# A change to a kernel

A Trainium2 kernel in raw Bass. Each change is traced through the code before it is run; then its result is given, and at the end why.

## The inputs

From the reference program:

~~~python
D_MODEL = 1024
BATCH = 1
SEQ = 512
DEPTH = 2
HEAD_DIM = 64
GROUP_HEADS = 4
GROUP_WIDTH = GROUP_HEADS * HEAD_DIM
N_GROUPS = 4
D_MIX = N_GROUPS * GROUP_WIDTH
NSA_HEADS = GROUP_HEADS
GDN_HEADS = GROUP_HEADS
MLSTM_HEADS = GROUP_HEADS
CMP_STRIDE = 16
CMP_BLOCK = 2 * CMP_STRIDE
CMP_HIDDEN = 256
SLC_BLOCK = 64
N_SLC = 16
N_LOCAL_SLC = 2
WINDOW = 512
Q_BLOCK = 128
FORCE = 1e6
N_BUCKETS = 32
MAX_DISTANCE = 128
SC_WIDTH = 3
GDN_CONV = 4
GDN_CHUNK = 64
MLSTM_CHUNK = 64
D_FF = 2816
N_SUBLAYERS = 3
EPS = 1e-6
D_IN = sum(s for _, s in IN_LAYOUT)
D_MIX_2 = D_MODEL
D_SGU = D_MIX_2 // 2
SGU_GROUPS = 4
SGU_GROUP_DIM = D_SGU // SGU_GROUPS
CHUNK = 128
D_ATTN = D_MIX_2 - D_SGU
N_HEADS = 4
HEAD_DIM_2 = D_ATTN // N_HEADS // 2
V_HEAD_DIM = 2 * HEAD_DIM_2
ROT_DIM = HEAD_DIM_2 // 4
ROPE_THETA = 500000.0
CONV_WIDTH = 3
D_IN_2 = 2 * D_SGU + 3 * D_ATTN
_first_inputs = second_inputs
_narrow_inputs = second_inputs
_drawn_inputs = setup_inputs
def setup_inputs(seed=0):
    out = dict(first_inputs(seed))
    for name, value in second_inputs(seed + 1).items():
        if name != "x":
            out[name + "_2"] = value
    return out
def setup_inputs(seed=0):
    import zlib
    import numpy as np
    out = dict(_drawn_inputs(seed))
    spreads = {}
    factors = {'q_norm_g': 8.0,
     'k_norm_g': 8.0,
     'gdn_norm_g': 8.0,
     'mlstm_norm_g': 8.0,
     'mix_norm_g': 2.828,
     'lambda_q1_2': 4.917,
     'lambda_k1_2': 3.483}
    for name, (base, spread) in spreads.items():
        noise = np.random.default_rng([zlib.crc32(name.encode()), seed]).standard_normal(out[name].shape)
        drawn = base * np.exp(spread * noise) if base else spread * noise
        out[name] = jnp.asarray(drawn.astype(out[name].dtype))
    for name, factor in factors.items():
        out[name] = (out[name] * factor).astype(out[name].dtype)
    return out
~~~

## The kernel

This version passes the check below. Parts that the changes do not touch are left out, as marked.

~~~python
from contextlib import ExitStack
import numpy as np
import concourse.bass as bass
from concourse import mybir
F32 = mybir.dt.float32
F32R = mybir.dt.float32r
I32 = mybir.dt.int32
ALU = mybir.AluOpType
ACT = mybir.ActivationFunctionType
AX = mybir.AxisListType
P = 128
T = 512
TT = T // P
D = 1024
KT = D // P
# ... lines 16 to 18 left out
KH = FT // 2
# ... lines 20 to 56 left out
C_SMB = C_MLS + 1
C_SMA = C_SMB + 1
C_POS = C_SMA + 1
C_END1 = C_POS + 16
V_IN = 0
N_IN2 = 20
V_OUT = V_IN + N_IN2
V_UP = V_OUT + KT
V_DN = V_UP + 2 * FT
E_NORM = 0
E_FIN = E_NORM + 2 * KT
E_SGU = E_FIN + KT
E_SUB = E_SGU + 4
E_LAM = E_SUB + 1
E_LIN = E_LAM + 4
E_CW = E_LIN + 2
E_CB = E_CW + 6 * FT
E_END = E_CB + 2 * FT
QU, QV, QQ, QK_, QA, QY = 0, 4, 8, 12, 16, 20
# ... lines 76 to 85 stand in the diff
PA_Q, PA_KS, PA_KW, PA_KC, PA_VC, PA_VSW, PS, PB_B, PB_C, PB_X = 0, 2, 3, 4, 5, 6, 7, 8, 10, 12
PC_Q, PC_K, PC_V, PC_Z, PD_Q, PD_K, PD_V, PD_O = 14, 16, 18, 20, 22, 24, 26, 28
R_I, R_F, R_AL, R_BE = 32, 64, 68, 96
K_BE, K_GC, K_A, K_M, NCOL = 12, 16, 20, 24, 28
H = 4
HD = 64
NB = 32
NCB = 31
MASKED = -1e30
Y_EARLY = (PA_Q, PA_Q + 1, PB_B, PB_B + 1, PD_O, PD_O + 1)
Y_HIGH = (PA_VSW, PB_C, PB_X, PB_X + 1, PC_V, PC_V + 1)
NE = len(Y_EARLY)
K_EARLY = (0, 1, 2, 3, 6, 7)
K_LATE = (4, 5)
A_BANK = (4, 6)
TURN_BANK = (0, 1, 4, 5)
KQ_BANK = (6, 7, 2, 3)
PARTS = {"turned": (0, 6), "first_state": (6, 12), "u1": (12, 15), "s1": (15, 18), "u2": (18, 21), "s2": (21, 24),
         "u3": (24, 30), "last": (30, 42), "normed": (42, 48)}
# ... lines 105 to 113 left out
SEAM_W = (2, 0, 1, 2)
# ... lines 115 to 131 left out
    at = {}
# ... lines 133 to 200 left out
    at = {}
# ... lines 202 to 242 left out
HALVES = (slice(0, W2), slice(W2, T))
# ... lines 244 to 247 left out
FIRST_COUNTS = {"w_in0": 688, "w_in1": 688, "w_hi": 86, "w_lo": 86, "w_used": 86, "sil": 4, "g_mul": 4, "g_hi": 44,
# ... lines 249 to 263 left out
SECOND_COUNTS = {"w_in0": 704, "w_in1": 704, "w_hi": 88, "w_lo": 88, "w_used": 88, "sil": 22, "g_mul": 22, "g_hi": 22,
# ... lines 265 to 395 left out
def build(nc, a, out):
    ctx = ExitStack()
    with ctx:
# ... lines 399 to 416 left out
        wR = [place(f"wR{i}", [P, KH, P]) for i in range(2)]
# ... lines 418 to 432 left out
        W3 = ((wH[0], wL[0]), (wH[1], wL[1]), third)
# ... lines 434 to 463 left out
        def pmv(name, tile, shape, dt=F32):
            return place(name, shape, dt, at=o_g + int(tile * TB))
# ... lines 466 to 557 left out
        CFC = place("CFC", [P, TT, H], at=o_s + 1984)
        V6 = pmv("V6", 26, [P, TT, P])
        LL = [pmv(f"LL{i}", 34 + 4 * i, [P, H, T]) for i in range(2)]
        PTR = [pmv(f"PTR{i}", PD_Q + i, [P, T]) for i in range(4)]
        YA = pmv("YA", 42, [P, TT, H * HD])
        YT = pmv("YT", 27, [P, H, HD])
        YQ = pmv("YQ", PD_Q, [P, TT, H * HD])
        o_bm = o_cst_end["bm"]
        COS = place("COS", [P, T], at=o_bm)
        SIN = place("SIN", [P, T], at=o_bm + TB)
        CMASK = place("CMASK", [P, T], at=o_bm + 2 * TB)
        WS = place("WS", [P, 4, P], at=o_bm + 3 * TB)
        BS = place("BS", [P, 4, P], at=o_cst_end["cb"])
        POSI = place("POSI", [P, T], I32, at=o_misc - 4 * TB)
        ANG = hf[:, 0, :]
        TRN = hf[:, 1, :]
        VG = [pmv(f"VG{g}", 36 + g, [P, TT, P]) for g in range(4)]
        SQ2 = [(hf, xn)[g // 2][:, g % 2, :] for g in range(4)]
        LG = [pmv(f"LG{i}", 24 + 2 * i, [P, 2, T]) for i in range(2)]
# ... lines 577 to 582 stand in the diff
        YD = pmv("YD", 28, [P, TT, 4 * P])
        YDQ = pmv("YDQ", 32, [P, TT, 4 * P])
        MX2 = place("MX2", [P, 2, 2], at=o_s)
        NX2 = place("NX2", [P, 2, 2], at=o_s + 32)
        SM2 = place("SM2", [P, 2, 2], at=o_s + 64)
        RC2 = place("RC2", [P, 4, 2], at=o_s + 96)
        RT2 = place("RT2", [P, 2, 1], at=o_s + 128)
        LQ = place("LQ", [P, 2], at=o_s + 160)
        LE = place("LE", [P, 2], at=o_s + 192)
        NL = place("NL", [P, 1], at=o_s + 224)
        HR2 = place("HR2", [P, TT, 4], at=o_s + 256)
        XG = [htv(f"XG{m}", m, [P, T]) for m in range(KT)]
        RT = acc[:, :, :].rearrange("p a b -> p (a b)")
        ident = cst[:, X_ID:X_ID + P]
        ones = cst[:, X_ONE:X_ONE + P]
        heads = cst[:, X_BO:X_BO + P]
        causal = cst[:, X_CM:X_CM + P]
        causalT = cst[:, X_CMT:X_CMT + P]
        tri = cst[:, X_TRI:X_TRI + P]
# ... lines 602 to 611 left out
        S = Names()
# ... lines 613 to 620 left out
        S.const_in = sem("const_in", False)
        S.x_in = sem("x_in", False)
        S.x_turned = sem("x_turned", False)
        S.x_copied = sem("x_copied", False)
        S.tab_in = sem("tab_in", False)
        S.tab_set = sem("tab_set", False)
        S.bias_ps = sem("bias_ps", False)
        S.bias_sb = sem("bias_sb", False)
        S.bias_out = sem("bias_out", False)
        S.skew_in = sem("skew_in", False)
        S.bm_ps = sem("bm_ps", False)
        S.bm_set = sem("bm_set", False)
        S.cb_set = sem("cb_set", False)
        S.fin = sem("fin", False)
        S.stored = sem("stored", False)
        S.pos_in = sem("pos_in", False)
        S.trig_v = sem("trig_v", False)
        S.trig_a = sem("trig_a", False)
        S.flat = sem("flat", False)
        S.cond = sem("cond", False)
        S.sq0 = sem("sq0")
        S.sq0_used = sem("sq0_used", False)
        S.ada0_done = sem("ada0_done", False)
        S.w_in0 = sem("w_in0")
        S.w_in1 = sem("w_in1")
        S.w_hi = sem("w_hi")
        S.w_lo = sem("w_lo")
        S.w_used = sem("w_used")
        S.sil = sem("sil")
        S.g_mul = sem("g_mul")
        S.g_hi = sem("g_hi")
        S.g_lo = sem("g_lo")
        S.x_new = sem("x_new")
        S.x_mid = sem("x_mid")
        S.x_part = sem("x_part")
        S.r_in0 = sem("r_in0")
        S.r_in1 = sem("r_in1")
        S.r_in = [S.r_in0, S.r_in1]
        S.q_sum = sem("q_sum")
        S.q_hi = sem("q_hi")
        S.q_lo = sem("q_lo")
        S.q_p = sem("q_p")
        S.q_c = sem("q_c")
        S.q_v = sem("q_v")
        S.q_s = sem("q_s")
        S.t_s = sem("t_s")
        S.t_hi = sem("t_hi")
        S.t_lo = sem("t_lo")
        S.t_d = sem("t_d")
        S.c_zero = sem("c_zero")
        S.o_used = sem("o_used")
        S.x_half = sem("x_half")
        S.par_in = sem("par_in", False)
        S.ada_in0 = sem("ada_in0")
        S.ada_in1 = sem("ada_in1")
        S.ada_in2 = sem("ada_in2")
        S.ada_in3 = sem("ada_in3")
        S.ada_sum = sem("ada_sum")
        S.ada_done = sem("ada_done")
        S.mod_set = sem("mod_set")
        S.pool = sem("pool")
        S.sumsq = sem("sumsq")
        S.ms = sem("ms")
        S.ln = sem("ln")
        S.rstd = sem("rstd")
        S.last_sq = sem("last_sq")
        S.half_ps = sem("half_ps")
        S.hf = sem("hf")
        S.h_hi = sem("h_hi")
        S.h_lo = sem("h_lo")
        S.mixc_in0 = sem("mixc_in0")
        S.mixc_in1 = sem("mixc_in1")
        S.mixc_in2 = sem("mixc_in2")
        S.mixc_in3 = sem("mixc_in3")
        S.pm = sem("pm")
        S.cv = sem("cv")
        S.conv_silu = sem("conv_silu")
        S.g_sig = sem("g_sig")
        S.sm_v = sem("sm_v")
        S.sm_a = sem("sm_a")
        S.ar_ps = sem("ar_ps")
        S.colp = sem("colp")
        S.b_pool = sem("b_pool")
        S.b_cv = sem("b_cv")
        S.b_ss = sem("b_ss")
        S.b_rs = sem("b_rs")
        S.n_sq = sem("n_sq")
        S.n_ss = sem("n_ss")
        S.n_rs = sem("n_rs")
        S.n_out = sem("n_out")
        S.n_swap = sem("n_swap")
        S.d_nmp = sem("d_nmp")
        S.d_nm = sem("d_nm")
        S.d_vt = sem("d_vt")
        S.d_vd = sem("d_vd")
        S.d_one = sem("d_one")
        S.d_s = sem("d_s")
        S.d_wd = sem("d_wd")
        S.d_wt = sem("d_wt")
        S.d_nd = sem("d_nd")
        S.d_post = sem("d_post")
        S.d_sv = sem("d_sv")
        S.o_sq = sem("o_sq")
        S.o_v = sem("o_v")
        S.o_rs = sem("o_rs")
        S.o_t = sem("o_t")
        S.c_kt = sem("c_kt")
        S.c_v1 = sem("c_v1")
        S.c_vt = sem("c_vt")
        S.c_a = sem("c_a")
        S.c_bp = sem("c_bp")
        S.c_gp = sem("c_gp")
        S.c_grp = sem("c_grp")
        S.c_v2 = sem("c_v2")
        S.c_kk = sem("c_kk")
        S.c_kq = sem("c_kq")
        S.c_qd = sem("c_qd")
        S.c_xt = sem("c_xt")
        S.c_nk = sem("c_nk")
        S.c_z = sem("c_z")
        S.c_zc = sem("c_zc")
        S.c_xz = sem("c_xz")
        S.c_xu = sem("c_xu")
        S.c_zp = sem("c_zp")
        S.c_pu = sem("c_pu")
        S.c_u = sem("c_u")
        S.c_uc = sem("c_uc")
        S.c_w = sem("c_w")
        S.c_wc = sem("c_wc")
        S.c_wp = sem("c_wp")
        S.c_vn = sem("c_vn")
        S.c_o = sem("c_o")
        S.c_od = sem("c_od")
        S.c_sp = sem("c_sp")
        S.c_st = sem("c_st")
        S.a_x2 = sem("a_x2")
        S.a_x2h = sem("a_x2h")
        S.a_x2l = sem("a_x2l")
        S.a_v = sem("a_v")
        S.a_v6 = sem("a_v6")
        S.a_yc = sem("a_yc")
        S.a_exp = sem("a_exp")
        S.a_cmp = sem("a_cmp")
        S.a_cv = sem("a_cv")
        S.a_s = sem("a_s")
        S.a_l = sem("a_l")
        S.a_nm = sem("a_nm")
        S.a_e = sem("a_e")
        S.a_t = sem("a_t")
        S.a_tc = sem("a_tc")
        S.a_pv = sem("a_pv")
        S.a_yv = sem("a_yv")
        S.y_hi = sem("y_hi")
        S.y_lo = sem("y_lo")
        S.w_in = [S.w_in0, S.w_in1]
        S.ws_in = S.ada_in0
        S.bs_in = S.ada_in1
        S.ws_set = S.b_pool
        S.lam_v = S.b_cv
        S.lam_ps = S.b_ss
        S.lam_e = S.b_rs
        S.gelu = S.conv_silu
        S.rot_ps = S.c_kt
# ... lines 784 to 798 left out
        S.s_diff = S.a_cv
# ... lines 800 to 815 left out
        def at(s, n):
            return base[s.num] + n
# ... lines 818 to 821 left out
        def _(sp):
# ... lines 823 to 836 left out
            def unit(u, src, tiles, n, first=False):
                if not first:
                    sp.wait_ge(S.w_lo, at(S.w_lo, u - 1))
                sp.dma_start(wR[n][:, 0:tiles, :], src).then_inc(S.w_in[n], 16)
# ... lines 841 to 858 left out
            def ffn(f, ubase, udn, l, w13, wq, w2, n, c, c_end):
# ... lines 860 to 885 left out
                for half, (q0, q1) in enumerate(((0, Q_A - 1), (Q_A, NQ - 1))):
# ... lines 887 to 896 left out
                    sp.dma_start(wR[1][:, :, :], w2[l, KT * half + 1]).then_inc(S.w_in[1], 16)
# ... lines 898 to 950 left out
            def layer2(l):
# ... lines 952 to 955 left out
                stream(V_IN, N_IN2, a["w_in2"], l, KT)
                stream(V_OUT, KT, a["w_out2"], l, KT)
                stream(V_UP, 2 * FT, a["w_up"], l, KT)
# ... lines 959 to 970 left out
        def _(act):
            def hi(u, count, tiles, n, first=False):
# ... lines 973 to 975 left out
                act.activation(wH[n][:, 0:tiles, :], wR[n][:, 0:tiles, :], ACT.Copy).then_inc(S.w_hi, 1)
            def hi_in(p, tiles):
                act.wait_ge(S.w_in[p % 2], at(S.w_in[p % 2], 16 * ((U_IN + p) // 2 + 1)))
                act.wait_ge(S.w_used, at(S.w_used, U_IN + freed(p) + 1))
                high = (wH[0], wH[1], third[0])[buffer(p)]
                act.activation(high[:, 0:tiles, :], wR[p % 2][:, 0:tiles, :], ACT.Copy).then_inc(S.w_hi, 1)
            def hi_third(u, tiles=KT):
                act.wait_ge(S.w_in[0], at(S.w_in[0], 16 * (u // 2 + 1)))
                act.activation(third[0][:, 0:tiles, :], wR[0][:, 0:tiles, :], ACT.Copy).then_inc(S.w_hi, 1)
            def hi_seam(u, i, used=None):
                act.wait_ge(S.w_in[i % 2], at(S.w_in[i % 2], 16 * ((u + i) // 2 + 1)))
                if used is not None:
                    act.wait_ge(S.w_used, at(S.w_used, used))
                act.activation(W3[SEAM_W[i]][0][:, 0:KT, :], wR[i % 2][:, 0:KT, :], ACT.Copy).then_inc(S.w_hi, 1)
            def hi_four(u, tiles):
                act.wait_ge(S.w_in[0], at(S.w_in[0], 16 * (u // 2 + 3)))
                act.wait_ge(S.w_used, at(S.w_used, u + 2))
                act.activation(wH[0][:, 0:tiles, :], wR[0][:, 0:tiles, :], ACT.Copy).then_inc(S.w_hi, 1)
            def seam(n, u, xnew, load=True):
# ... lines 995 to 997 left out
                hi_seam(u, 1, u - 1)
# ... lines 999 to 1002 left out
            def sum_high(f, sub, i):
                t = TPART[i]
                act.wait_ge(S.t_s, at(S.t_s, 4 * f + i + 1))
                if t in (0, 3):
                    act.activation(tH[t][:, :, :], tF[t][:, :, :], ACT.Copy).then_inc(S.t_hi, 1)
# ... lines 1008 to 1019 left out
            def group1(f, q):
                raw_in(f, q)
                act.activation(G1[0], RW[kind(q)][:, 0:2 * TT, :], ACT.Copy).then_inc(S.q_hi, 1)
            def single(f, q, n, slot):
                act.activation(slots[slot][0], RW[kind(q)][:, n * TT:(n + 1) * TT, :], ACT.Copy).then_inc(S.q_hi, 1)
            def group2(f, q):
                act.wait_ge(S.q_sum, of(S.q_sum, f, 4, 0, count(4, 0, q) + 2))
                act.activation(G2[0], sA[:, :, :], ACT.Copy).then_inc(S.q_hi, 1)
            def group3(f, q):
                act.wait_ge(S.q_sum, of(S.q_sum, f, 4, 0, count(4, 0, q) + 4))
                act.activation(G3[0], sB[:, :, :], ACT.Copy).then_inc(S.q_hi, 1)
            def keep_p1(f, q):
                after(f, q, 1)
                act.activation(p1s, P_OUT[1], ACT.Copy).then_inc(S.q_c, 1)
            def g_high(f, q):
                tile = q + 2 - (NC if q >= Q_A else 0)
                act.wait_ge(S.q_v, of(S.q_v, f, 7, 1, n_g(q)))
                act.activation(gHc[:, tile, :], gf[:, :], ACT.Copy).then_inc(S.g_hi, 1)
            def down_high(u, j, half):
                act.wait_ge(S.w_in[j % 2], at(S.w_in[j % 2], 16 * ((u + j) // 2 + 1)))
                raw = wR[j % 2] if j else RW[1]
                high = wH[j % 2] if j < KT - 1 else far[0][:, :, :] if half else tail[0]
                act.activation(high, raw[:, 0:KH, :], ACT.Copy).then_inc(S.w_hi, 1)
# ... lines 1043 to 1092 left out
            def ffn(f, sub, ubase, udn, between=None, after=None):
# ... lines 1094 to 1098 left out
                def pair_high(i):
                    act.wait_ge(S.g_mul, at(S.g_mul, 2 * f + i + 1))
                    act.activation(gHc[:, i, :], gf[:, :], ACT.Copy).then_inc(S.g_hi, 1)
                act.preload_act_table(ACT.Silu)
                hi_seam(ubase, 3, ubase + 1)
# ... lines 1104 to 1126 left out
                hi_seam(udn + 2 * KT, 0)
            def plain(ubase, pairs, tiles, next_tiles, ahead=0, between=None):
# ... lines 1129 to 1135 left out
                if next_tiles:
                    hi_seam(ubase + 2 * pairs, 0)
# ... lines 1138 to 1151 left out
            def norm(n, sub, u, xnew, start=False, wide=False):
                for e, c in enumerate(HALVES):
                    if e == 0:
                        last_norm(n, 0)
                    for k in range(KT):
# ... lines 1157 to 1163 left out
                        if e == 0 and k == KT - 2:
                            hi_seam(u, 2, None if start else u)
# ... lines 1166 to 1195 left out
            def softmax_a(n, h):
                i, b = n // 2, n % 2
                if n:
# ... lines 1199 to 1203 left out
                    act.activation(PTR[h][:, 0:w], bank[6 + h % 2][:, 0:w], ACT.Copy).then_inc(S.a_tc, 1)
# ... lines 1205 to 1211 left out
            def step(name, *k):
# ... lines 1213 to 1223 left out
                elif name == "d_scales":
                    h, = k
                    act.wait_ge(S.d_nmp, at(S.d_nmp, h + 1))
                    act.activation(NM[h], bank[SCALE_BANK[h]][:, :], ACT.Copy, scale=-1.0).then_inc(S.d_nm, 1)
# ... lines 1228 to 1231 left out
                elif name == "blocks":
                    act.wait_ge(S.a_x2, at(S.a_x2, 5 * k[0] + 5))
                    act.activation(X2HL[k[0]][:, :, 0:32], X2[:, :, :], ACT.Copy).then_inc(S.a_x2h, 1)
# ... lines 1235 to 1261 left out
                elif name == "c_turn":
                    act.wait_ge(S.a_cmp, at(S.a_cmp, 7))
                    act.activation(PCT[:, :, :], bank[5][:, :].rearrange("p (t c) -> p t c", t=TT), ACT.Copy).then_inc(S.a_exp, 1)
# ... lines 1265 to 1276 left out
            def mix_c():
                for p in range(2):
                    act.wait_ge(S.c_vt, at(S.c_vt, p + 1))
                    act.activation(VTM[p][:, :, :], bank[2 + p][:, :].rearrange("p (t c) -> p t c", t=TT),
                                   ACT.Copy).then_inc(S.c_a, 1)
# ... lines 1282 to 1289 left out
                for t in range(TT):
                    mm = act.activation(YA[:, t, :], YA[:, t, :], ACT.Copy, scale=HR[:, 0, t:t + 1])
# ... lines 1292 to 1295 left out
                for h in range(H):
                    act.wait_ge(S.c_xt, at(S.c_xt, h + 1))
                    act.activation(XX[h][:, :, :], bank[TURN_BANK[h]][:, :].rearrange("p (t c) -> p t c", t=TT),
                                   ACT.Copy).then_inc(S.c_a, 1)
                for k in range(1, 7):
                    for h in range(H):
# ... lines 1302 to 1305 left out
                        act.activation(ZZ[h][r, :, c], bank[h][r, :].rearrange("p (t c) -> p t c", t=TT)[:, :, c],
                                       ACT.Copy).then_inc(S.c_zc, 1)
# ... lines 1308 to 1325 left out
                for p in range(2):
                    act.wait_ge(S.c_w, at(S.c_w, p + 1))
                    act.activation(WW[p][:, :], bank[2 + p][:, :], ACT.Copy).then_inc(S.c_wc, 1)
                def out_high(u, tiles=NE):
                    hi(U_OUT + u, (U_OUT + u) // 2 + 1, tiles, u % 2)
                for t in range(TT):
                    act.wait_ge(S.c_o, at(S.c_o, t + 1))
                    act.activation(OD[:, t, :], bank[5 + t % 2][:, 0:H * HD], ACT.Copy).then_inc(S.c_od, 1)
                    out_high(3 + t)
                head_out(2)
                out_high(7)
                out_high(8, KT)
                for j in range(2):
                    act.wait_ge(S.o_v, at(S.o_v, n_o_y(5 + j)))
                    act.activation(hH[:, j, :], pm[:, PC_Z + j, :], ACT.Copy).then_inc(S.y_hi, 1)
                out_high(9, KT)
            def early_high(i0):
                for i in (i0, i0 + 1):
                    act.activation(YH[i][:, :], pm[:, Y_EARLY[i], :], ACT.Copy).then_inc(S.y_hi, 1)
            def mix_out():
                for m in range(KT - 1):
                    if m == TT - 1:
                        hi_seam(U_UP2, 0)
# ... lines 1349 to 1354 left out
            for k in range(KT):
                act.wait_ge(S.x_turned, k + 1)
                act.activation(xT[:, k, :], bank[k][:, :], ACT.Copy).then_inc(S.x_copied, 1)
# ... lines 1358 to 1367 left out
            act.activation(BROW[:, 0:512], bank[0][0:H, :], ACT.Copy)
            act.activation(BROW[:, 512:640], bank[1][0:H, 0:P], ACT.Copy)
            for b, c, w in ((2, 0, 512), (3, 512, 512), (4, 1024, 32)):
                mm = act.activation(CROW[:, c:c + w], bank[b][0:H, 0:w], ACT.Copy)
# ... lines 1372 to 1374 left out
            for b in range(2):
                hi_seam(0, b)
            def bias_tables():
                for h in range(H):
                    act.wait_ge(S.bm_ps, h + 1)
                    act.activation(bm[:, h, :], bank[4 + h][:, :], ACT.Copy).then_inc(S.bm_set, 1)
# ... lines 1381 to 1401 left out
            def attend(n):
                b = n % 2
                if 2 <= n < 18:
# ... lines 1405 to 1409 left out
                    act.activation(ADT[b][:, 0:w], bank[4][:, 0:w], ACT.Copy).then_inc(S.s_tsb, 1)
# ... lines 1411 to 1419 left out
            def step2(name, *k):
# ... lines 1421 to 1436 left out
                elif name == "v_turn":
                    for g in range(4):
                        act.wait_ge(S.vg_t, at(S.vg_t, g + 1))
                        act.activation(VG[g][:, :, :], bank[2 + g][:, :].rearrange("p (t c) -> p t c", t=TT),
                                       ACT.Copy).then_inc(S.vg_sb, 1)
                elif name == "values":
                    h, = k
                    act.wait_ge(S.va_t, at(S.va_t, h + 1))
                    act.activation(VA[h], bank[7][:, :].rearrange("p (t c) -> p t c", t=TT), ACT.Copy).then_inc(S.va_sb, 1)
# ... lines 1446 to 1448 left out
                    y_root(*k)
                elif name == "y_split":
                    act.wait_ge(S.o_v, at(S.o_v, 3 * k[0] + 3))
                    y_high(k[0])
                elif name == "out_third":
                    out_high(1)
                elif name == "gelu_u":
                    for g in range(3):
                        gelu_u(g)
                elif name == "u_split":
                    for g in range(3):
                        act.wait_ge(S.mix_y, at(S.mix_y, g + 1))
                        y_high(3 + g)
            def y_high(i):
                act.activation(YH2[i], pm[:, Y2_TILES[i], :], ACT.Copy).then_inc(S.y_hi, 1)
            def gelu_u(g):
                act.wait_ge(S.pm, at(S.pm, landed2(QU + g)))
                act.activation(pm[:, QU + g, :], pm[:, QU + g, :], ACT.Gelu_apprx_tanh).then_inc(S.gelu, 1)
# ... lines 1467 to 1473 stand in the diff
            def mixers2():
                hi_seam(V_IN, 3, V_IN + 1)
                steps2(1, 3)
                for p in range(2, N_IN2):
                    for q in range(4):
                        if q == 3 and p < N_IN2 - 1:
                            hi(V_IN + p + 2, (V_IN + p + 2) // 2 + 1, KT, p % 2)
                        steps2(p, q)
                out_high(2)
                gelu_u(3)
                log_exp()
# ... lines 1485 to 1493 stand in the diff
                def last_tap(i, half, b):
                    tile = i + FT * half
                    act.activation(xn[:, half, :], bank[b][:, :], ACT.Identity, bias=par[:, bass.ds(E_CB + tile, 1)],
                                   scale=par[:, bass.ds(E_CW + 3 * tile + 2, 1)]).then_inc(S.f_tap, 1)
                def turn(i, tiles, b=0):
                    if not later(i):
                        hi_seam(ubase, 3, ubase + 1)
                    elif isinstance(i, int) and i == 1:
                        hi_four(ubase, tiles)
                    else:
                        hi_ahead(ubase, i, 0, tiles)
                    act.wait_ge(S.w_used, at(S.w_used, ubase + 2 * i + 1))
                    act.wait_ge(S.g_mul, at(S.g_mul, i))
                    last_tap(i, 0, b)
                    first = isinstance(i, int) and i == 1
                    if first:
                        hi_ahead(ubase, i, 1, tiles)
                    act.wait_ge(S.f_conv, at(S.f_conv, 4 * i + 2))
                    act.activation(sil[:, :], xn[:, 0, :], ACT.Silu).then_inc(S.sil, 1)
                    act.wait_ge(S.w_used, at(S.w_used, ubase + 2 * i + 2))
                    last_tap(i, 1, b + 1)
# ... lines 1515 to 1522 left out
            def layer2(l):
# ... lines 1524 to 1527 left out
                seam(1, V_UP, KT)
                norm(1, 1, V_UP, KT)
                up2(V_UP, KH)
# ... lines 1531 to 1547 left out
        def _(dve):
# ... lines 1549 to 1557 left out
            def lo_third(u, tiles=KT):
                dve.wait_ge(S.w_hi, at(S.w_hi, u + 1))
                dve.tensor_tensor(third[1][:, 0:tiles, :], wR[0][:, 0:tiles, :], third[0][:, 0:tiles, :].bitcast(F32),
                                  ALU.subtract).then_inc(S.w_lo, 1)
            def lo(u, tiles, n):
                dve.wait_ge(S.w_hi, at(S.w_hi, u + 1))
                dve.tensor_tensor(wL[n][:, 0:tiles, :], wR[n][:, 0:tiles, :], wH[n][:, 0:tiles, :].bitcast(F32),
                                  ALU.subtract).then_inc(S.w_lo, 1)
            def lo_in(p, tiles):
                dve.wait_ge(S.w_hi, at(S.w_hi, U_IN + p + 1))
                high, low = ((wH[0], wL[0]), (wH[1], wL[1]), third)[buffer(p)]
                dve.tensor_tensor(low[:, 0:tiles, :], wR[p % 2][:, 0:tiles, :], high[:, 0:tiles, :].bitcast(F32),
# ... lines 1570 to 1631 left out
            def down_low(u, j, half):
                dve.wait_ge(S.w_hi, at(S.w_hi, u + j + 1))
                raw = wR[j % 2] if j else RW[1]
                high, low = (wH[j % 2], wL[j % 2]) if j < KT - 1 else [w[:, :, :] for w in far] if half else tail
                dve.tensor_tensor(low, raw[:, 0:KH, :], high.bitcast(F32), ALU.subtract).then_inc(S.w_lo, 1)
            def chunk(f, sub, q0, q1, u, half, c=None):
                def strassen(q, last):
                    lo, hi = HALVES
# ... lines 1640 to 1643 left out
                    total(f, q, 2, P_OUT[2], p1s, sil[:, lo])
# ... lines 1645 to 1658 left out
                    total(f, q, 7, P_OUT[7], x4s, gf[:, lo])
# ... lines 1660 to 1694 left out
            def ffn(f, sub, n, ubase, udn, gates, ahead, part, rest=None):
# ... lines 1696 to 1703 left out
                lo_seam(ubase, 3)
# ... lines 1705 to 1737 left out
                lo_seam(u + KT, 0)
                ahead()
                add_last(0, 3, sub, part)
                lo_seam(u + KT, 1)
# ... lines 1742 to 1752 left out
            def lo_seam(u, i):
                dve.wait_ge(S.w_hi, at(S.w_hi, u + i + 1))
                high, low = W3[SEAM_W[i]]
                dve.tensor_tensor(low[:, 0:KT, :], wR[i % 2][:, 0:KT, :], high[:, 0:KT, :].bitcast(F32),
                                  ALU.subtract).then_inc(S.w_lo, 1)
            def down(ubase, sub, next_tiles, part, ahead=None, between=None):
                def tile(m, b, tiles):
                    for n in range(2):
                        lo(ubase + 2 * m + 2 + n, tiles, n)
                    dve.wait_ge(S.w_used, at(S.w_used, ubase + 2 * m + 2))
                    add_to_x(m, b, sub)
                def last():
                    if next_tiles:
                        lo_seam(ubase + 2 * KT, 0)
# ... lines 1767 to 1769 left out
                    if next_tiles:
                        lo_seam(ubase + 2 * KT, 1)
# ... lines 1772 to 1782 left out
            def project_in(ubase, count, bcol, next_tiles):
                def turn(i, tiles):
                    for n in range(2):
                        if n or later(i):
                            lo(ubase + 2 * i + n + 2, tiles, n)
# ... lines 1788 to 1797 left out
            def norm(n, sub, u, last=None, wide=None):
                def full(e, k):
                    return hf[:, k % 2, HALVES[e]] if wide is None else HB[e][k // TT][:, k % TT, :]
                def high(e, k):
# ... lines 1802 to 1804 left out
                def low(e, k):
# ... lines 1806 to 1812 left out
                for e in range(2):
                    dve.wait_ge(S.rstd, at(S.rstd, 2 * n + e + 1))
                    high(e, 0)
                    high(e, 1)
                    for k in range(KT):
                        low(e, k)
                        if e == 0 and k == 1 and last:
                            add_last(1, last[0], last[1], u)
                        if k + 2 < KT:
                            if wide is None:
                                dve.wait_ge(S.h_lo, at(S.h_lo, 2 * KT * n + KT * e + k + 1))
                            high(e, k + 2)
                    if e == 0:
                        lo_seam(u, 2)
# ... lines 1827 to 2121 left out
            def mix_c():
# ... lines 2123 to 2215 left out
                def out_low(u, tiles=NE):
                    lo(U_OUT + u, tiles, u % 2)
# ... lines 2218 to 2248 left out
                for t in range(1, TT):
# ... lines 2250 to 2254 left out
                    out_low(2 + t)
# ... lines 2256 to 2258 left out
                out_low(6)
# ... lines 2260 to 2262 left out
                out_low(7)
# ... lines 2264 to 2268 left out
                out_low(8, KT)
                add_part(7)
            def mix_out():
                dve.wait_ge(S.x_part, at(S.x_part, KT))
                lo(U_OUTC + 1, KT, 1)
                for m in range(KT - 1):
                    if m == TT:
                        lo_seam(U_UP2, 0)
# ... lines 2277 to 2283 left out
                lo_seam(U_UP2, 1)
# ... lines 2285 to 2290 left out
            def prepare_start():
# ... lines 2292 to 2294 left out
                for b in range(2):
                    lo_seam(0, b)
# ... lines 2297 to 2397 left out
            def attend(n):
# ... lines 2399 to 2404 left out
                if 1 <= n < 17:
# ... lines 2406 to 2418 left out
                    dve.scalar_tensor_tensor(AD[b][:, 0:w], LG[b][:, 1, 0:w], RT2[:, b, :], LG[b][:, 0, 0:w], ALU.mult,
                                             ALU.add).then_inc(S.s_diff, 1)
                if n < 16:
                    i, b = n % TT, n % 2
                    w = (i + 1) * P
                    for m in range(2):
                        dve.wait_ge(S.s_ps, at(S.s_ps, 2 * n + m + 1))
                        if n >= 2:
                            dve.wait_ge(S.s_diff, at(S.s_diff, n - 1))
# ... lines 2428 to 2430 left out
                    dve.wait_ge(S.s_max, at(S.s_max, 2 * n + 2))
                    dve.tensor_scalar(NX2[:, b, :], MX2[:, b, :], -HD ** -0.5, None, ALU.mult).then_inc(S.s_neg, 1)
            def y_reduce(h):
                dve.wait_ge(S.o_sq, at(S.o_sq, h + 1))
                dve.tensor_reduce(HR2[:, :, h], YDQ[:, :, h * P:(h + 1) * P], AX.X, ALU.add).then_inc(S.o_v, 1)
            def y_scale(h):
                dve.wait_ge(S.o_rs, at(S.o_rs, h + 1))
                o = YD[:, :, h * P:(h + 1) * P]
                dve.tensor_tensor(o, o, bc(HR2[:, :, h:h + 1], [P, TT, P]), ALU.mult).then_inc(S.o_v, 1)
            def y_out(h):
                dve.wait_ge(S.o_t, at(S.o_t, h + 1))
                dve.tensor_scalar(pm[:, QY + h, :], bank[7][:, :], col(E_SUB), col(E_LIN + 1), ALU.mult,
                                  ALU.mult).then_inc(S.o_v, 1)
            def y_low(i):
                dve.wait_ge(S.y_hi, at(S.y_hi, i + 1))
                dve.tensor_tensor(YL2[i], pm[:, Y2_TILES[i], :], YH2[i].bitcast(F32), ALU.subtract).then_inc(S.y_lo, 1)
            def u_mul(g):
                dve.wait_ge(S.gelu, at(S.gelu, 4 + g + 1))
                y = pm[:, QU + g, :]
# ... lines 2450 to 2456 stand in the diff
                if name == "lam_in":
                    r = slice(0, HD)
                    dve.tensor_tensor(LQ[r, :], par[r, E_LAM:E_LAM + 2], par[r, E_LAM + 2:E_LAM + 4], ALU.mult).then_inc(S.lam_v, 1)
                elif name == "lam_out":
                    dve.wait_ge(S.lam_e, at(S.lam_e, 1))
                    dve.scalar_tensor_tensor(NL[:, :], LE[:, 0:1], -1.0, LE[:, 1:2], ALU.mult, ALU.add).then_inc(S.lam_v, 1)
                    dve.wait_ge(S.lam_v, at(S.lam_v, 2))
                    dve.tensor_tensor(NL[:, :], NL[:, :], par[:, E_LIN:E_LIN + 1], ALU.subtract).then_inc(S.lam_v, 1)
                elif name == "v_norm":
                    for g in range(4):
                        dve.wait_ge(S.n_rs, at(S.n_rs, g + 1))
                        y = pm[:, QV + g, :]
                        dve.scalar_tensor_tensor(y, y, col(E_SGU + g), bank[2 + g][:, :], ALU.mult, ALU.mult).then_inc(S.n_out, 1)
                elif name == "v_bias":
                    dve.wait_ge(S.bs_in, at(S.bs_in, 16))
                    for g in range(4):
                        dve.wait_ge(S.mixed, at(S.mixed, g + 1))
                        dve.tensor_tensor(pm[:, QV + g, :].rearrange("p (t c) -> p t c", t=TT),
# ... lines 2475 to 2491 left out
                elif name == "out_third":
                    out_low(1)
                elif name == "u_mul":
                    attend(19)
                    dve.wait_ge(S.mix_b, at(S.mix_b, 4))
                    for g in range(3):
                        u_mul(g)
                elif name == "u_split":
                    for g in range(3):
                        y_low(3 + g)
            def steps2(p, q):
                for s in PLACE2.get((p, q), ()):
                    step2(*s)
            def mixers2():
                def keep(p):
                    dve.wait_ge(S.w_used, at(S.w_used, V_IN + p + 1))
                    dve.tensor_copy(pm[:, ORDER2[p], :], bank[2 if p == 2 else p % 2][:, :]).then_inc(S.pm, 1)
                for p in range(2):
                    keep(p)
                lo_seam(V_IN, 3)
                steps2(1, 3)
                for p in range(2, N_IN2):
# ... lines 2514 to 2538 stand in the diff
                def taps(i, half, b):
                    dve.wait_ge(S.f_tap, at(S.f_tap, 2 * i + half + 1))
                    for d in (1, 2):
                        y = xn[:, half, d:]
                        dve.scalar_tensor_tensor(y, bank[b][:, 0:T - d], par[:, bass.ds(E_CW + 3 * (i + FT * half) + 2 - d, 1)],
                                                 y, ALU.mult, ALU.add).then_inc(S.f_conv, 1)
                        dve.wait_ge(S.f_conv, at(S.f_conv, 4 * i + 2 * half + d))
                def turn(i, tiles, b=0):
                    if not later(i):
                        lo_seam(ubase, 3)
                    elif not isinstance(i, int) or i > 1:
                        lo(ubase + 2 * i + 2, tiles, 0)
                    taps(i, 0, b)
                    first = isinstance(i, int) and i == 1
                    if first:
                        lo(ubase + 2 * i + 3, tiles, 1)
                    taps(i, 1, b + 1)
                    if not later(i):
                        lo(ubase + 4, tiles, 0)
                    dve.wait_ge(S.sil, at(S.sil, i + 1))
                    dve.tensor_tensor(gf[:, :], xn[:, 1, :], sil[:, :], ALU.mult).then_inc(S.g_mul, 1)
                    if later(i) and not first:
                        lo(ubase + 2 * i + 3, tiles, 1)
# ... lines 2562 to 2570 left out
            def layer2(l):
# ... lines 2572 to 2574 left out
                norm(1, 1, V_UP, (4, 0))
                up2(V_UP, KH)
# ... lines 2577 to 2767 left out
        def _(pe):
# ... lines 2769 to 2806 left out
            def open_three(u, n, late=False, ss=True):
                def part(j, e, k):
                    wh, wl = W3[SEAM_W[j]]
                    c = HALVES[e]
                    o = bank[j][:, c]
                    pe.matmul(o, wh[:, k, :], hH[:, k, c], start=k == 0, stop=False)
                    pe.matmul(o, wl[:, k, :], hH[:, k, c], start=False, stop=False)
                    mm = pe.matmul(o, wh[:, k, :], hL[:, k, c], start=False, stop=k == KT - 1)
# ... lines 2815 to 2835 left out
            def product(o, w, bh, bl):
                wh, wl = w
                for k in range(TT):
                    pe.matmul(o, wh[:, k, :], bh(k), start=k == 0, stop=False)
                    pe.matmul(o, wl[:, k, :], bh(k), start=False, stop=False)
                    mm = pe.matmul(o, wh[:, k, :], bl(k), start=False, stop=k == TT - 1)
# ... lines 2842 to 2850 left out
            def strassen(f, q, j, t_done=False):
                lo = count(4, 3, q) + 7 * j
                ready(f, lo + 2)
# ... lines 2854 to 2859 left out
                ready(f, lo + 3)
# ... lines 2861 to 2863 left out
                ready(f, lo + 4)
                mult(3, slots[5], of_h(TT, HH))
                mult(7, slots[6], of_t(2))
            def classical(f, q, j=0, slot=5):
                def half(o, w, k0, start):
                    wh, wl = w
                    for k in range(TT):
                        r = k0 + k
                        pe.matmul(o, wh[:, k, :], hH[:, r, :], start=start and k == 0, stop=False)
                        pe.matmul(o, wl[:, k, :], hH[:, r, :], start=False, stop=False)
                        mm = pe.matmul(o, wh[:, k, :], hL[:, r, :], start=False, stop=not start and k == TT - 1)
                    return mm
                lo = count(4, 3, q) + 7 * j
                ready(f, lo + 1)
# ... lines 2878 to 2885 left out
                ready(f, lo + 2)
# ... lines 2887 to 2891 left out
                ready(f, lo + 3)
                half(bank[1][:, :], slots[slot], 0, False).then_inc(S.q_p, 1)
            def rows(o, w, k0, k1, c=slice(0, T)):
                wh, wl = w
                for k in range(k0, k1):
                    pe.matmul(o, wh[:, k, :], gHc[:, k, c], start=k == 0, stop=False)
                    pe.matmul(o, wl[:, k, :], gHc[:, k, c], start=False, stop=False)
                    mm = pe.matmul(o, wh[:, k, :], gLc[:, k, c], start=False, stop=k == KH - 1)
# ... lines 2900 to 3352 left out
            def out_parts(name):
                for i in range(*PARTS[name]):
# ... lines 3355 to 3362 left out
                    wh, wl = third if u == 2 else (wH[u % 2], wL[u % 2])
                    pe.matmul(o, wh[:, k, :], YH[k][:, :], start=k == 0, stop=False)
                    pe.matmul(o, wl[:, k, :], YH[k][:, :], start=False, stop=False)
                    mm = pe.matmul(o, wh[:, k, :], YL[k][:, :], start=False, stop=k == NE - 1)
# ... lines 3367 to 3465 left out
            def attend(n):
# ... lines 3467 to 3477 left out
                if 2 <= n < 18:
                    u = n - 2
                    pe.wait_ge(S.s_diff, at(S.s_diff, u + 1))
# ... lines 3481 to 3551 left out
            def mixers2():
                open_three(V_IN, 0)
# ... lines 3554 to 3556 left out
                for p in range(3, N_IN2):
                    pe.wait_ge(S.w_lo, at(S.w_lo, V_IN + p + 1))
# ... lines 3559 to 3564 left out
                        steps2(p, q)
            def up2(ubase, n):
                def second(i, o):
                    pe.wait_ge(S.w_lo, at(S.w_lo, ubase + 2 * i + 2))
                    if o is None:
                        pe.wait_ge(S.f_conv, at(S.f_conv, 4 if isinstance(i, int) else 4 * i))
                        products(bank[1][:, :], 1, KT, hH, hL, 0, True, True)
                    else:
                        products_third(o)
                def turn(i):
                    pe.wait_ge(S.w_lo, at(S.w_lo, ubase + 2 * i + 1))
                    pe.wait_ge(S.f_conv, at(S.f_conv, 2 if isinstance(i, int) else 4 * i - 2))
                    products(bank[0][:, :], 0, KT, hH, hL, 0, True, True)
                    second(i, None)
                open_three(ubase, n)
                second(1, bank[3][:, :])
                turn(2)
                with pe.Fori(3, FT) as i:
# ... lines 3583 to 3589 stand in the diff
                        pe.matmul(o, wh[:, k, :], YH2[i][:, c], start=i == 0, stop=False)
                        pe.matmul(o, wl[:, k, :], YH2[i][:, c], start=False, stop=False)
                        mm = pe.matmul(o, wh[:, k, :], YL2[i][:, c], start=False, stop=i == KT - 1)
                    if i1 == KT:
                        mm.then_inc(done, 1)
                pe.wait_ge(S.w_lo, at(S.w_lo, V_OUT + 2))
                for i in range(3):
                    pe.wait_ge(S.y_lo, at(S.y_lo, i + 1))
                    rows(0, i, i + 1)
                pe.wait_ge(S.pm, at(S.pm, N_IN2))
                rows(1, 0, 3)
                for i in range(3, KT - 1):
                    pe.wait_ge(S.y_lo, at(S.y_lo, i + 1))
                    for m in range(2):
                        rows(m, i, i + 1)
                pe.wait_ge(S.w_lo, at(S.w_lo, V_OUT + 3))
                pe.wait_ge(S.s_max, at(S.s_max, 32))
                rows(2, 0, 3)
                y_turn(3)
# ... lines 3609 to 3613 left out
                for m in range(3, KT):
                    pe.wait_ge(S.w_lo, at(S.w_lo, V_OUT + m + 1))
                    pe.wait_ge(S.x_new, at(S.x_new, OUT2_ADDED[m]))
# ... lines 3617 to 3625 left out
            def layer2(l):
                mixers2()
                out2()
                up2(V_UP, 1)
# ... lines 3630 to 3800 left out
~~~

## The check

Each version is built for the chip and then run in the instruction-level simulator with its race detector on. The run must end, and the outputs must be finite and agree with the reference within bounds. A version can fail by a data race, a semaphore race, a deadlock, NaN or inf, wrong values, a read of memory that it has not written, or a refusal by the build. The simulator fills memory that was never written with NaN and refuses most reads of bytes that still belong to an earlier tile.

## Change 1, to the kernel above

~~~diff
--- before.py
+++ after.py
@@ -76,10 +76,10 @@
 Y2_TILES = (QY, QY + 1, QY + 2, QU, QU + 1, QU + 2, QU + 3, QY + 3)
 Y2_ROWS = (4, 5, 6, 0, 1, 2, 3, 7)
 Y2_SPLIT = ((QQ, QK_), (QQ + 1, QK_ + 1), (QQ + 2, QK_ + 2), (40, 41), (42, 43), (QQ + 3, QK_ + 3))
-OUT2_W = (0, 2, 1, 0, 2, 1, 0, 1)
-OUT2_FREED = (-1, -18, 0, 1, 2, 3, 4, 6)
-OUT2_BANK = (0, 1, 2, 1, 0, 1, 0, 3)
-OUT2_ADDED = (0, 0, 0, 2, 1, 4, 5, 5)
+OUT2_W = (0, 2, 1, 3, 0, 2, 1, 3)
+OUT2_FREED = (-1, -18, 0, 0, 1, 2, 3, 4)
+OUT2_BANK = (0, 1, 2, 3, 0, 1, 0, 3)
+OUT2_ADDED = (0, 0, 0, 0, 1, 2, 5, 4)
 ROT = 16
 TURN = (6.28125, 0.0019350051879882812, float(2 * np.pi - 6.28125 - 0.0019350051879882812))
 ROUND = 1.5 * 2 ** 23
@@ -577,6 +577,7 @@
         AD = [pmv(f"AD{i}", 36 + i, [P, T]) for i in range(2)]
         ADT = [pmv(f"ADT{i}", 38 + i, [P, T]) for i in range(2)]
         RTM = [pmv(f"RTM{i}", 42 + i, [P, T]) for i in range(2)]
+        W4 = W3 + ((pmv("w4H", 24, [P, KT, P], F32R), pmv("w4L", 26, [P, KT, P], F32R)),)
         YH2 = [pmv(f"YH2{i}", t[0], [P, T], F32R)[:, :] for i, t in enumerate(Y2_SPLIT)] + [hH[:, 6, :], hH[:, 7, :]]
         YL2 = [pmv(f"YL2{i}", t[1], [P, T], F32R)[:, :] for i, t in enumerate(Y2_SPLIT)] + [hL[:, 6, :], hL[:, 7, :]]
         VA = [pm[:, QA + h, :].rearrange("p (t c) -> p t c", t=TT) for h in range(4)]
@@ -1467,7 +1468,7 @@
             def out_high(m):
                 act.wait_ge(S.w_in[m % 2], at(S.w_in[m % 2], 16 * ((V_OUT + m) // 2 + 1)))
                 act.wait_ge(S.w_used, at(S.w_used, V_OUT + OUT2_FREED[m]))
-                act.activation(W3[OUT2_W[m]][0][:, 0:KT, :], wR[m % 2][:, 0:KT, :], ACT.Copy).then_inc(S.w_hi, 1)
+                act.activation(W4[OUT2_W[m]][0][:, 0:KT, :], wR[m % 2][:, 0:KT, :], ACT.Copy).then_inc(S.w_hi, 1)
             def steps2(p, q):
                 for s in PLACE2.get((p, q), ()):
                     step2(*s)
@@ -1485,9 +1486,11 @@
                 act.wait_ge(S.mix_y, at(S.mix_y, 4))
                 y_high(6)
                 y_root(3)
+                act.wait_ge(S.s_diff, at(S.s_diff, 16))
+                out_high(3)
                 act.wait_ge(S.o_v, at(S.o_v, 12))
                 y_high(7)
-                for m in range(3, KT):
+                for m in range(4, KT):
                     out_high(m)
                 hi_seam(V_UP, 0)
             def up2(ubase, next_tiles):
@@ -2450,7 +2453,7 @@
                 dve.tensor_tensor(y, y, pm[:, QV + g, :], ALU.mult).then_inc(S.mix_y, 1)
             def out_low(m):
                 dve.wait_ge(S.w_hi, at(S.w_hi, V_OUT + m + 1))
-                high, low = W3[OUT2_W[m]]
+                high, low = W4[OUT2_W[m]]
                 dve.tensor_tensor(low[:, 0:KT, :], wR[m % 2][:, 0:KT, :], high[:, 0:KT, :].bitcast(F32),
                                   ALU.subtract).then_inc(S.w_lo, 1)
             def step2(name, *k):
@@ -2514,25 +2517,28 @@
                     for q in range(4):
                         if q == 3:
                             keep(p)
-                            if p < N_IN2 - 1:
-                                lo(V_IN + p + 2, KT, p % 2)
                         steps2(p, q)
+                        if q == 3 and p < N_IN2 - 1:
+                            lo(V_IN + p + 2, KT, p % 2)
                 u_mul(3)
                 out_low(2)
                 y_low(6)
                 y_reduce(3)
                 y_scale(3)
+                out_low(3)
                 y_out(3)
                 y_low(7)
             def mix_out2():
                 for m in range(KT - 1):
-                    if m > 1:
-                        out_low(m + 2) if m + 2 < KT else lo_seam(V_UP, 0)
+                    if 1 < m < KT - 3:
+                        out_low(m + 3)
                     dve.wait_ge(S.w_used, at(S.w_used, V_OUT + m + 1))
                     dve.scalar_tensor_tensor(xT[:, m, :], bank[OUT2_BANK[m]][:, :], gate[:, m:m + 1], xT[:, m, :],
                                              ALU.mult, ALU.add).then_inc(S.x_new, 1)
                     if m == 1:
-                        out_low(3)
+                        out_low(4)
+                    elif m == KT - 3:
+                        lo_seam(V_UP, 0)
                 add_last(0, OUT2_BANK[KT - 1], 0, 1)
                 lo_seam(V_UP, 1)
             def up2(ubase, next_tiles):
@@ -3583,7 +3589,7 @@
                     turn(i)
             def out2():
                 def rows(m, i0, i1, c=slice(0, T), b=0, done=S.w_used):
-                    wh, wl = W3[OUT2_W[m]]
+                    wh, wl = W4[OUT2_W[m]]
                     o = bank[OUT2_BANK[m] + b][:, c]
                     for i in range(i0, i1):
                         k = Y2_ROWS[i]
~~~

### Trace

1. The hunks, in order.
 - Tables: `OUT2_W` becomes (0,2,1,3,0,2,1,3), `OUT2_FREED` (-1,-18,0,0,1,2,3,4), `OUT2_BANK` (0,1,2,3,0,1,0,3), `OUT2_ADDED` (0,0,0,0,1,2,5,4).
 - `W4` adds a fourth high/low pair at pm tiles 24 and 26, [128, 8, 128] F32R.
 - ACT `out_high` indexes `W4`.
 - ACT tail of `mixers2`: `out_high(3)` moves up behind a new wait on `s_diff` 16, and the later loop starts at 4.
 - DVE `out_low` indexes `W4`.
 - DVE `mixers2`: at q == 3, `steps2` now precedes `lo`, and `out_low(3)` is inserted between `y_scale(3)` and `y_out(3)`. In `mix_out2` the lows run three ahead and `lo_seam(V_UP, 0)` moves to m == 5.
 - PE `rows` takes its weights from `W4`.

2. Space. One tile is T * 4 = 2048 bytes, and [P, 8, 128] in four-byte elements is 4096 bytes per partition, or two tiles. So w4H covers tiles 24-25 and w4L tiles 26-27. `YD` starts at 28 and `QY + 3` is 23, so neither is touched. `LG[0]` is at 24-25 and `LG[1]` at 26-27, which are exactly the same bytes. Both are views of existing memory, so no space is added.

3. Does w4H overwrite live `LG`? The readers shown are the DVE `scalar_tensor_tensor` calls on `LG[b]`, under `1 <= n < 17`, which increment `s_diff` 16 times. ACT waits for 16 before `out_high(3)`. The w4L write is DVE's own `out_low(3)`, which waits `w_hi` 24, an increment that follows the same `s_diff` wait. The printed LG reads are ordered by semaphore, so this closes.

4. Order of units. V_OUT = 20 and V_UP = 28. ACT highs run 22 (`out_high(2)`), 23 (`out_high(3)`), then 24 to 27, then 28. DVE lows run 22, 23, then 24 at m=1 after the add, 25 at m=2, 26 at m=3, 27 at m=4, 28 at m=5 after the add, and 29 at the end. Every unit appears once and in order.

5. Can the inserted `out_low(3)` deadlock? It waits `w_hi` 24. ACT reaches it after `y_root(3)`, whose input comes from `y_reduce(3)`, issued earlier on DVE. `out_high(3)` also needs `w_used` 20 (all in-projections) and unit 23 in wR[1]. `sp.wait_ge(S.w_lo, at(S.w_lo, u - 1))` gives `w_lo` 22 for that load, which means units through 21. All of these precede it, so no cycle shows.

6. The DVE swap at q == 3. A step at (p, 3) now runs before `lo` of unit p+2. Of the lows, PE needs only `w_lo` of p+1 to work on product p, and DVE has already lowered unit p+1, so steps tied to PE's same position are not blocked. If "out_third" stood at (18, 3), unit 21 would be lowered before unit 20. `PLACE2` is left out, so nothing is charged here. At (19, q) the swap has no effect.

7. PSUM reuse.
 - m=4 in bank 0 needs m=0 added: `x_new` 1, listed 1.
 - m=5 in bank 1 needs m=1: 2, listed 2.
 - m=6 in bank 0 needs m=4: 5, listed 5.
 - m=7 in bank 3 needs m=3: 4, listed 4.
 
 Up to m=6, DVE reads the bank after `w_used` V_OUT+m+1. The first use of bank 3, by m=3, depends partly on left-out attention lines, so no fault is claimed there.

8. Weight buffers within the projection.
 - m=4 reuses pair 0 of m=0: needs `w_used` V_OUT+1, `OUT2_FREED[4]` = 1.
 - m=5 reuses pair 2 (third) of m=1: needs +2, listed 2.
 - m=6 reuses pair 1 of m=2: +3, listed 3.
 - m=7 reuses pair 3 of m=3: +4, listed 4.
 
 All four are exact.

9. The hand-over to the next stream. After the loop ACT runs `hi_seam(V_UP, 0)`. `SEAM_W[0]` is 2, so it writes `W3[2][0]`, the high half of third. In `hi_seam` the `w_used` wait sits under `if used is not None`, and this call passes no `used`. The only wait is `w_in[0]` at 16*(28//2+1) = 240. Who last reads third? With the new table it is m=5 (unit 25), and its completion is `w_used` 26.

10. Which earlier waits could supply `w_used` 26? ACT's preceding `out_high(7)` waits V_OUT+4 = 24, which says only that m=3 is finished. `out_high(7)` also needs unit 27 loaded, and that load follows `w_lo` 26. The load of unit 28 follows `w_lo` 27, meaning unit 26 is lowered. DVE issues that `out_low(6)` at m=3, before its wait for `w_used` 24 and after its wait for 23. So none of these chains goes past `w_used` 24.

11. A run by hand. PE finishes m=2, so `w_used` is 23. ACT makes high 26, and DVE lowers it after adding m=2; `w_lo` becomes 27 and SP fetches unit 28 into wR[0]. PE finishes m=3, so `w_used` is 24, and ACT runs `out_high(7)`, then `hi_seam(V_UP, 0)` as soon as the fetch lands. PE may be in m=4 with m=5 still to read `wh` = third[0]. The ACT write replaces unit 25's high part with unit 28's. Nothing orders the two, and the engines run independently unless a semaphore stands between them, as the Trainium skill's architecture page states.

12. Does the moved DVE line cover it? `lo_seam(V_UP, 0)` comes after DVE's `w_used` V_OUT+6 wait at m=5, which protects only third's low half. It runs after ACT's high write and cannot delay it. Before the change, third's last user was m=4 (`w_used` 25), and `out_high(7)` waited V_OUT+6, so the unguarded seam call was covered. The new `OUT2_FREED[7]` of 4 removes that cover while third's last use moves later, to m=5.

13. The other seam buffers. `hi_seam(u, 1, u - 1)` writes pair 0, last read by m=4 (25), and waits 27. `hi_seam(u, 2, ...)` in `norm` waits 28 for pair 1, last read by m=6 (27). Both close.

14. Weighing. The fourth pair, the banks and the deadlock question close on the printed lines. The unordered ACT write of third[0] against PE's m=5 weight reads does not, and the work before it makes a real overlap likely. The wrong weights would follow from that same access, which the race detector should report first. A left-out line of the SP stream could add a wait, but the printed `unit` has none on `w_used`. The forecast is a data race in SBUF.

Verdict before the run: it fails with a data race (chance of passing: 7 in 100).

### Result

The version failed with a data race.

~~~text
RaceCondition: Single-core race (core 0)
WRITE(wH_56) without proper synchronization with prior op READ(wH_56) which is PE instruction #13237, but this WRITE is only synchronized with PE instructions through #13201.
Prior Instruction I-24472 :  PE Matmult out=[dt.float32@bank1_set:[[512, 128], [1, 512]]] in=[dt.float32r@YL23_250_set:[[512, 128], [1, 512]], dt.float32r@wH_56_set+2944:[[3968, 128], [1, 128]]] start_tensor_calc=False stop_tensor_calc=False tile_size=(128, 128) tile_position=(0, 0) 
Current Instruction I-4468 : ACT Activation wait:S[w_in0]>=1616 out=[dt.float32r@wH_56_set+2944:[[3968, 128], [1, 1024]]] in=[dt.float32@wR0_54_set:[[1408, 128], [1, 1024]], 0, 1, 0] func=ActivationFunctionType.Copy  update:S[w_hi]++1
~~~

## Trying a fix

Steps 9 to 11 found this: `wH_56` is third's high half, 1616 is two first layers' 688 plus 240, and PE #13237 is matmul 36 after #13201, in m=5. The seam call must itself wait for `w_used` 26; raising `OUT2_FREED[7]` would also hold back unit 27.

~~~diff
--- before.py
+++ after.py
@@ -1493,5 +1493,5 @@
                 for m in range(4, KT):
                     out_high(m)
-                hi_seam(V_UP, 0)
+                hi_seam(V_UP, 0, V_UP - 2)
             def up2(ubase, next_tiles):
                 def last_tap(i, half, b):
~~~

`V_UP - 2` is 26, the count PE gives when m=5 has finished its last read of third, so the ACT write is ordered after it. PE's m=5 needs only `w_lo` 26 and `x_new` 2, neither of which depends on unit 28, so the new wait closes no cycle. No count or space changes. The other seam calls already wait far enough. A second fault in the left-out users of bank 3 or tiles 24 to 27 remains the main risk. Chance of passing: 88 in 100.

The patched version passed the check.

The run confirms the added wait on `w_used` 26 (simulator only, not on a chip). It cures the fault: the high half of `third` is overwritten after m=5, its last reader, and the wait reaches exactly that far. It gives up the unsafe overlap of this write with m=4 and m=5, and keeps the fourth pair and every other line of the change. One point of the try is loose: the message gives `wH_56` 3968 elements per partition, and third's high half is the 1024 of them from 2944 on.

## Why change 1 failed

The deciding rule is that a write to a reused buffer must be ordered, directly or through other waits, after the buffer's last reader; the code and the message show it broken. In the first version the last reader of `third` was m=4 (`w_used` 25), and `OUT2_FREED[7]` = 6 made ACT wait for 26 before the seam call. The Trainium skill's architecture overview calls unsynchronised access a real hazard. A chip could therefore multiply unit 28's weights into m=5 (not run).

The trace in hindsight. The forecast of a data race was right, and by the true cause. Steps 9 to 12 decided it, and they hold: the unguarded call, the last reader at 26, the cover of only 24, and the lost cover of `OUT2_FREED[7]`.

Step 6 left open the order of steps at (18, 3), because `PLACE2` is not printed, and step 7 left open the first use of bank 3. Step 3 covered only the printed readers of tiles 24 to 27. The patched version keeps these edits and passes, which settles them for this check. Step 5's account of `y_root(3)` rested partly on left-out lines; the same pass shows no deadlock there. Step 14's remark on a possible left-out SP wait is settled by the message, which shows no synchronisation past #13201. The trace named no second fault, and the passing run shows none.

To carry over. When the rotation of reused buffers or its freed counts change, recompute for each later write, the first writes of the following stream included, which product last reads the buffer, and check that a wait reaches that product. An unguarded write may have been covered only by an earlier, stricter wait.
